# A change to a kernel

A Trainium2 kernel in Tile for eight cores. Each change is traced through the code before it is run; then its result is given, and at the end why.

## The inputs

From the reference program:

~~~python
D_MODEL = 1024
BATCH = 1
SEQ = 1024
DEPTH = 1
D_MIX = D_MODEL
ATT_HEADS = 8
ATT_HEAD_DIM = 64
ATT_WIDTH = ATT_HEADS * ATT_HEAD_DIM
DILATED_GROUPS = ((128, 1), (512, 4), (2048, 16))
ATT_BLOCK = 128
MLSTM_HEADS = 4
MLSTM_HEAD_DIM = 128
MLSTM_WIDTH = MLSTM_HEADS * MLSTM_HEAD_DIM
MLSTM_CHUNK = 64
MLSTM_CONV = 4
D_FF = 2816
FFN_CONV = 3
EPS = 1e-6
PROJ_WIDTH = 3 * ATT_WIDTH + 4 * MLSTM_WIDTH + 2 * MLSTM_HEADS
SPLITS = (ATT_WIDTH, 2 * ATT_WIDTH, 3 * ATT_WIDTH,
          3 * ATT_WIDTH + MLSTM_WIDTH, 3 * ATT_WIDTH + 2 * MLSTM_WIDTH,
          3 * ATT_WIDTH + 3 * MLSTM_WIDTH, 3 * ATT_WIDTH + 4 * MLSTM_WIDTH,
          3 * ATT_WIDTH + 4 * MLSTM_WIDTH + MLSTM_HEADS)
kernel_name = "hymba_dilated_mlstm_convffn"
_first_inputs = setup_float32
_narrow_inputs = setup_float32
~~~

The reference program's inputs, by name, type and shape, before any split over the cores:

~~~text
x: bfloat16 [1, 1024, 1024]
w_in: bfloat16 [1, 1024, 3592]
mlstm_conv_w: bfloat16 [1, 4, 1024]
mlstm_conv_b: bfloat16 [1, 1024]
mlstm_i_bias: bfloat16 [1, 4]
mlstm_f_bias: bfloat16 [1, 4]
att_out_norm_w: bfloat16 [1, 512]
mlstm_out_norm_w: bfloat16 [1, 512]
w_out: bfloat16 [1, 1024, 1024]
mixer_norm_w: bfloat16 [1, 1024]
ffn_norm_w: bfloat16 [1, 1024]
w_ffn_up: bfloat16 [1, 1024, 5632]
ffn_conv_w: bfloat16 [1, 3, 5632]
ffn_conv_b: bfloat16 [1, 5632]
w_ffn_down: bfloat16 [1, 2816, 1024]
final_norm_w: bfloat16 [1024]
~~~

## The kernel

This version passes the check below. Lines that stand in the diff are not repeated here, as marked.

~~~python
import math
from contextlib import ExitStack
import ml_dtypes
import numpy as np
import concourse.bass as bass
from concourse import mybir
ACTF = mybir.ActivationFunctionType
ALU = mybir.AluOpType
AX = mybir.AxisListType
BF = mybir.dt.bfloat16
F32 = mybir.dt.float32
GROUPS = [list(range(8))]
EPS = 1e-6
NEG = -1e30
def input_shard_spec():
    return {
        "mlstm_i_bias": (None, ("core_a", "core_b")),
        "mlstm_f_bias": (None, ("core_a", "core_b")),
    }
def _bf16_round(v):
    u = np.asarray(v, np.float32).view(np.uint32)
    r = ((u + 0x7FFF + ((u >> 16) & 1)) & 0xFFFF0000).astype(np.uint32)
    return r.view(np.float32)
def _bias_table():
    best = None
    for k in range(-400, 400):
        t = float(_bf16_round(np.float32(k / 256.0)))
        e = 0.0
        for m in (2.0, 3.0):
            e = max(e, abs(float(_bf16_round(np.float32(t + math.log(m)))) - (t + math.log(m))))
        if best is None or e < best[0]:
            best = (e, t)
    t = best[1]
    return [NEG, t, t + math.log(2.0), t + math.log(3.0)]
def _consts():
    tab = np.array(_bias_table(), np.float32)
    a = np.arange(128)
    q = np.zeros((128, 1024), np.float32)
    qt = np.zeros((128, 1024), np.float32)
    for c in range(8):
        d = (7 - c) * 128 + a[:, None] - a[None, :]
        cnt = ((d >= 0) & (d <= 128)).astype(int) + ((d >= 0) & (d <= 512) & (d % 4 == 0)) + ((d >= 0) & (d % 16 == 0))
        m = tab[cnt]
        q[:, c * 128:(c + 1) * 128] = m
        qt[:, c * 128:(c + 1) * 128] = m.T
    ident = np.eye(128, dtype=np.float32)
    sel = np.zeros((8, 8, 128), np.float32)
    for i in range(8):
        sel[i, i, :] = 1.0
    tri = np.triu(np.ones((8, 8), np.float32), 1)
    b = ml_dtypes.bfloat16
    cb = np.concatenate([ident, -ident, q, qt], axis=1).astype(b)
    return cb, ident, sel.reshape(8, 1024), tri
def kernel(tc, ins, outs):
    nc = tc.nc
    out = outs[0][0]
    x = ins["x"][0]
    w_in = ins["w_in"][0]
    w_out = ins["w_out"][0]
    w_up = ins["w_ffn_up"][0]
    w_dn = ins["w_ffn_down"][0]
    V_, S_, T_, G_ = nc.vector, nc.scalar, nc.tensor, nc.gpsimd
    ccb, cid, csel, ctri = _consts()
    cb_d = nc.inline_tensor(ccb, name="c_cb")
    id_d = nc.inline_tensor(cid, name="c_id")
    sel_d = nc.inline_tensor(csel, name="c_sel")
    tri_d = nc.inline_tensor(ctri, name="c_tri")
    pid = nc.partition_id()
    hid = pid // 2
    with ExitStack() as es:
        cp = es.enter_context(tc.sbuf_pool(name="cp", bufs=1))
        wk = es.enter_context(tc.sbuf_pool(name="wk", bufs=3))
        pp = es.enter_context(tc.psum_pool(name="pp", bufs=2))
        def bank(name):
            return pp.tile([128, 512], F32, name=name, tag="a", bufs=5)
        def small(shape, dt, name):
# ... lines 77 to 82 stand in the diff
        idb, nidb, bq, bqt = cbt[:, 0:128], cbt[:, 128:256], cbt[:, 256:1280], cbt[:, 1280:2304]
        vec = ct([64, 128], BF, "vec")
        vec2 = ct([8, 352], BF, "vec2")
        V_.memset(vec[:], 0.0)
        sy, ac = nc.sync, nc.scalar
        def load_x(i):
            sy.dma_start(X[:, i, :], x[i * 128:(i + 1) * 128, :])
        def load_w(eng, o, n, s):
            eng.dma_start(W[:, :, o:o + n], w_in[:, bass.ds(s, n)].rearrange("(k p) c -> p k c", p=128))
        load_x(0)
        ac.dma_start(vec[0:8, :], ins["mixer_norm_w"][0].rearrange("(k p) -> k p", p=128))
        sy.dma_start(cbt[:, 0:256], cb_d[:, 0:256])
# ... lines 95 to 109 stand in the diff
        tri = ct([8, 8], F32, "tri")
        sy.dma_start(tri[:], tri_d[:])
        cw = ins["mlstm_conv_w"][0].rearrange("j (e c) -> e j c", e=2)
# ... lines 113 to 129 stand in the diff
            sy.dma_start(vec2[4 * gv:4 * gv + 3, :], fw[:, bass.ds(gv * 2816 + pid * 352, 352)])
            sy.dma_start(vec2[4 * gv + 3:4 * gv + 4, :], fb[:, bass.ds(gv * 2816 + pid * 352, 352)])
        xown = ct([128, 1024], BF, "xown")
        for g in range(8):
            sy.dma_start(xown[g * 16:(g + 1) * 16, :], x[bass.ds(g * 128 + pid * 16, 16), :])
        WO = ct([128, 8, 1024], BF, "WO")
        sy.dma_start(WO[0:64], w_out[0:512, :].rearrange("(r p) c -> p r c", p=64))
        sy.dma_start(WO[64:128], w_out[512:1024, :].rearrange("(r p) c -> p r c", p=64))
        WU = ct([128, 8, 704], BF, "WU")
        sy.dma_start(WU[:, :, 0:352], w_up[:, bass.ds(pid * 352, 352)].rearrange("(k p) c -> p k c", p=128))
# ... lines 140 to 153 stand in the diff
        thO = ct([128, 8, 64], F32, "thO")
        Z = ct([128, 2, 8], F32, "Z")
# ... lines 156 to 215 stand in the diff
            gz = wk.tile([128, 2, 8], F32, name="gz", bufs=1)
            for u in range(2):
                V_.tensor_scalar(gz[:, u, :], Z[:, u, :], ibias[:, u:u + 1], None, op0=ALU.add)
            zf = gz[:, 1, :]
# ... lines 220 to 229 stand in the diff
            gr = wk.tile([8, 2, 128], F32, name="gr", bufs=1)
# ... lines 231 to 237 stand in the diff
            A = wk.tile([8, 128], F32, name="A", bufs=1)
# ... lines 239 to 255 stand in the diff
            Ac = wk.tile([128, 8], F32, name="Ac", bufs=1)
            V_.tensor_scalar(Ac[:], g5[:, 0, :], math.log(0.25 * 128 ** -0.5), None, op0=ALU.add)
            S_.activation(em[:, e * 4:e * 4 + 4], g5[:, 1, e * 4:e * 4 + 4], ACTF.Exp, scale=-1.0)
            Mb = bank("Mb")
            for l in range(4):
                i = e * 4 + l
                T_.matmul(Mb[:, l * 128:(l + 1) * 128], sel[:, i * 128:(i + 1) * 128], M[:], start=True, stop=True)
            for j in range(e * 4 + 4):
                lo = max(j * 128, e * 512)
                S_.activation(DT[:, j, lo:(e + 1) * 512], Mb[:, lo - e * 512:], ACTF.Exp, bias=Ac[:, j:j + 1], scale=-1.0)
# ... lines 266 to 274 stand in the diff
            T_.transpose(vp[:], vec[:], idb[0:64, 0:64])
# ... lines 276 to 300 stand in the diff
            n = (i + 1) * 128
            return [(c, min(c + 512, n)) for c in range(0, n, 512)]
        def att_tile(i):
            e, l = i // 4, i % 4
            n = (i + 1) * 128
            qs = slice(i * 128, (i + 1) * 128)
            prev = -3.0e38
            for (c, d) in chunks(i):
                Sb = bank("S")
                T_.matmul(Sb[:, 0:d - c], qT[:, qs], kT[:, c:d], start=True, stop=True)
                jk = wk.tile([128, 512], BF, name="jk", bufs=1)
                if d == n:
                    acc = m65[:, i, 64:65]
                else:
                    m1 = wk.tile([128, 1], F32, name="m1")
                    acc = m1[:]
                V_.tensor_tensor_reduce(out=jk[:, 0:d - c], in0=Sb[:, 0:d - c], in1=bq[:, 1024 - n + c:1024 - n + d],
                                        scale=1.0, scalar=prev, op0=ALU.add, op1=ALU.max, accum_out=acc)
                prev = acc
            yield
            mp = small([65, 128], F32, "mp")
            T_.matmul(mp[:], m65[:, i, :], nidb, start=True, stop=True)
            S_.copy(qT[64:65, qs], mp[64:65, :])
            yield
            PT = wk.tile([128, 8, 128], BF, name="PT", bufs=3)
            for (c, d) in chunks(i):
                ST = bank("ST")
                T_.matmul(ST[:, 0:d - c], idb, bqt[:, 1024 - n + c:1024 - n + d], start=True, stop=False)
                for j in range(c // 128, d // 128):
                    T_.matmul(ST[:, j * 128 - c:(j + 1) * 128 - c], kT[:, j * 128:(j + 1) * 128], qT[:, qs], start=False, stop=(j == d // 128 - 1))
                S_.activation(PT[:, c // 128:d // 128, :], ST[:, 0:d - c].rearrange("p (j t) -> p j t", t=128), ACTF.Exp)
            yield
            PM = wk.tile([128, 8, 128], BF, name="PM", bufs=2)
            for (c, d) in chunks(i):
                SM = bank("SM")
                for j in range(c // 128, d // 128):
                    T_.matmul(SM[:, j * 128 - c:(j + 1) * 128 - c], mqk[1][:, j * 128:(j + 1) * 128], mqk[0][:, qs], start=True, stop=True)
                V_.tensor_tensor(PM[:, c // 128:d // 128, :], SM[:, 0:d - c].rearrange("p (j t) -> p j t", t=128), DT[:, c // 128:d // 128, qs], ALU.mult)
            yield
            oa = small([128, 2, 65], F32, "oa")
            for j in range(i + 1):
                T_.matmul(oa[:, 0, :], PT[:, j, :], VV[:, j, 0, :], start=(j == 0), stop=(j == i))
            for j in range(i + 1):
                T_.matmul(oa[:, 1, :], PM[:, j, :], VV[:, j, 1, :], start=(j == 0), stop=(j == i))
            V_.tensor_copy(O4[e][:, l], oa[:])
# ... lines 346 to 352 stand in the diff
            d2 = wk.tile([128, 4, 2], F32, name="d2", bufs=1)
            V_.scalar_tensor_tensor(d2[:, :, 1], o[:, :, 1, 64], -1.0, em[:, e * 4:e * 4 + 4], op0=ALU.mult, op1=ALU.max)
            V_.tensor_tensor(d2[:, :, 1], o[:, :, 1, 64], d2[:, :, 1], ALU.max)
            V_.tensor_copy(d2[:, :, 0], o[:, :, 0, 64])
            V_.tensor_tensor(d2[:], d2[:], d2[:], ALU.mult)
# ... lines 358 to 368 stand in the diff
                (rv,) = cc.sems
                inc = cc.remote_dma_broadcast_einops(R1[e][:].bitcast(I32), Y[e][:].bitcast(I32), remote_sem=rv,
# ... lines 371 to 406 stand in the diff
                T_.matmul(po[:, dt * 64:(dt + 1) * 64], xown[:, ds_], idb[:, e * 64:(e + 1) * 64], start=(dt == 0), stop=False)
                for r in range(8):
                    T_.matmul(po[:, dt * 64:(dt + 1) * 64], WO[:, r, ds_], yT[:, r, :], start=False, stop=(r == 7 and dt == 7))
# ... lines 410 to 432 stand in the diff
                inc = cc.remote_dma_broadcast_einops(HT[e][:].rearrange("p r k t -> p r (k t)"), hT[e][:].rearrange("p k t -> p (k t)"),
                                                     remote_sem=rv, repeat="R p f -> S p R f")
                cc.wait_inc(rv, inc, acquire=[HT[e][:]])
        AR = ct([128, 9, 8, 64], BF, "AR", tag="W")
        RB = ct([128, 3, 8, 64], BF, "RB")
        AT = [[AR[:, 3 * e + c] for c in range(3)] for e in range(2)]
        RT = [[AR[:, 6 + c] for c in range(3)], [RB[:, c] for c in range(3)]]
        uc = ct([128, 6, 2], F32, "uc")
        def up(e, c):
            n = CN[c]
            ys = []
            for gv in range(2):
                pu = bank("pu")
                o = gv * 352 + c * 128
# ... lines 447 to 480 stand in the diff
            for c in range(3):
                n = CN[c]
                nc.sync.dma_start(WD[c][0:n], wdr[:, c * 128:c * 128 + n, :].rearrange("r p c -> p r c"))
        def down(e):
            pd = bank("pd")
            for c in range(3):
                n = CN[c]
                for r in range(8):
# ... lines 489 to 560 stand in the diff
~~~

## The check

Each version is built for the chip and then run in the instruction-level simulator with its race detector on. The run must end, and the outputs must be finite and agree with the reference within bounds. A version can fail by a data race, a semaphore race, a deadlock, NaN or inf, wrong values, a read of memory that it has not written, or a refusal by the build. The simulator fills memory that was never written with NaN and refuses most reads of bytes that still belong to an earlier tile. Tile gives a tile its slot at its first write; tiles of one tag take their slots in the order in which the code first writes them, while other ready work may be reordered; a deadlock over slots is found when the kernel is built.

## Change 1, to the kernel above

~~~diff
--- before.py
+++ after.py
@@ -77,6 +77,10 @@
             return pp.tile(shape, dt, name=name, tag="s", bufs=3)
         def ct(shape, dt, name, tag=None):
             return cp.tile(shape, dt, name=name, tag=tag or name)
+        mhalf = ct([128, 8], F32, "mhalf")
+        V_.memset(mhalf[:], -0.5)
+        warm = ct([128, 1], F32, "warm")
+        S_.activation(warm[:], mhalf[:, 0:1], ACTF.Exp)
         X = ct([128, 8, 1024], BF, "X")
         W = ct([128, 8, 578], BF, "W")
         cbt = ct([128, 2304], BF, "cbt")
@@ -95,15 +99,17 @@
         load_x(1)
         load_w(ac, 384, 64, 1024 + pid * 64)
         load_w(ac, 448, 64, 2560 + pid * 64)
+        load_x(2)
         load_w(ac, 512, 64, 3072 + pid * 64)
+        load_x(3)
         load_w(sy, 576, 1, 3584 + hid)
         load_w(sy, 577, 1, 3588 + hid)
-        load_x(2)
-        load_x(3)
+        idf = ct([128, 128], F32, "idf")
+        sy.dma_start(idf[:], id_d[:])
         load_w(sy, 0, 64, pid * 64)
         load_w(sy, 64, 64, 512 + pid * 64)
-        idf = ct([128, 128], F32, "idf")
-        sy.dma_start(idf[:], id_d[:])
+        load_w(sy, 128, 128, 1536 + hid * 128)
+        load_w(sy, 256, 128, 2048 + hid * 128)
         ibias = ct([128, 2], BF, "ibias")
         sy.dma_start(ibias[:, 0:1], ins["mlstm_i_bias"][0:1, 0:1].to_broadcast([128, 1]))
         sy.dma_start(ibias[:, 1:2], ins["mlstm_f_bias"][0:1, 0:1].to_broadcast([128, 1]))
@@ -113,17 +119,18 @@
         sy.dma_start(vec[24:28, :], cw[0, :, bass.ds(hid * 128, 128)])
         sy.dma_start(vec[28:32, :], cw[1, :, bass.ds(hid * 128, 128)])
         sy.dma_start(vec[32:34, :], ins["mlstm_conv_b"][0].rearrange("(e c) -> e c", e=2)[:, bass.ds(hid * 128, 128)])
-        load_w(sy, 128, 128, 1536 + hid * 128)
-        load_w(sy, 256, 128, 2048 + hid * 128)
-        sy.dma_start(cbt[:, 256:1280], cb_d[:, 256:1280])
         sel = ct([8, 1024], F32, "sel")
         sy.dma_start(sel[:], sel_d[:])
+        load_x(4)
+        load_x(5)
+        sy.dma_start(cbt[:, 256:1280], cb_d[:, 256:1280])
+        load_x(6)
+        load_x(7)
         sy.dma_start(cbt[:, 1280:], cb_d[:, 1280:])
-        for i in range(4, 8):
-            load_x(i)
         sy.dma_start(vec[8:16, :], ins["ffn_norm_w"][0].rearrange("(k p) -> k p", p=128))
         sy.dma_start(vec[16:24, 0:64], ins["att_out_norm_w"][0].rearrange("(k p) -> k p", p=64))
         sy.dma_start(vec[16:24, 64:128], ins["mlstm_out_norm_w"][0].rearrange("(k p) -> k p", p=64))
+        sy.dma_start(vec[40:48, :], ins["final_norm_w"][:].rearrange("(k p) -> k p", p=128))
         fw = ins["ffn_conv_w"][0]
         fb = ins["ffn_conv_b"]
         for gv in range(2):
@@ -140,14 +147,10 @@
         sy.dma_start(WU[:, :, 352:704], w_up[:, bass.ds(2816 + pid * 352, 352)].rearrange("(k p) c -> p k c", p=128))
         wdr = w_dn.rearrange("(r q) c -> r q c", q=352)
         CN = (128, 128, 96)
-        FN = ct([64, 1024], BF, "FN")
-        sy.dma_start(FN[:], ins["final_norm_w"][:].unsqueeze(0).to_broadcast([64, 1024]))
-        mhalf = ct([128, 8], F32, "mhalf")
-        V_.memset(mhalf[:], -0.5)
-        onesf = ct([64, 128], F32, "onesf")
+        onesf = ct([128, 128], F32, "onesf")
         V_.memset(onesf[:], 1.0)
-        ones1 = ct([128, 1], BF, "ones1")
-        V_.memset(ones1[:], 1.0)
+        onesb = ct([128, 128], BF, "onesb")
+        V_.memset(onesb[:], 1.0)
         xT = [ct([128, 8, 512], BF, f"xT{e}") for e in range(2)]
         VV = ct([128, 8, 2, 65], BF, "VV")
         V_.memset(VV[:, :, :, 64:65], 1.0)
@@ -156,60 +159,82 @@
         V_.memset(Z[:], 0.0)
         qT = ct([65, 1024], BF, "qT")
         kT = ct([65, 1024], BF, "kT")
-        V_.memset(kT[64:65, :], 1.0)
-        V_.memset(qT[64:65, :], 0.0)
+        G_.memset(kT[64:65, :], 1.0)
+        G_.memset(qT[64:65, :], 0.0)
         m65 = ct([128, 8, 65], BF, "m65")
-        V_.memset(m65[:], 0.0)
+        G_.memset(m65[:], 0.0)
         zero8 = ct([8, 128], F32, "zero8")
         V_.memset(zero8[:], 0.0)
         pm = ct([1, 9], F32, "pm")
         V_.memset(pm[:], 0.0)
+        I32 = mybir.dt.int32
+        def rsqrt(dst, v, shape, iters=3, twice=None):
+            p, n = shape
+            b = wk.tile([128, n], F32, name=f"nb{n}", bufs=1)
+            y = wk.tile([128, n], F32, name=f"ny{n}", bufs=1)
+            t = wk.tile([128, n], F32, name=f"nt{n}", bufs=1)
+            bi, yy, tt = b[0:p].bitcast(I32), y[0:p], t[0:p]
+            V_.tensor_scalar(bi, v.bitcast(I32), 1, None, op0=ALU.logical_shift_right)
+            V_.tensor_scalar(yy.bitcast(I32), bi, -1.0, float(0x5F3759DF), op0=ALU.mult, op1=ALU.add)
+            for it in range(iters):
+                V_.tensor_tensor(tt, yy, yy, ALU.mult)
+                V_.scalar_tensor_tensor(tt, tt, -0.5, v, op0=ALU.mult, op1=ALU.mult)
+                last = it == iters - 1
+                V_.scalar_tensor_tensor(dst if last else yy, tt, 1.5, yy, op0=ALU.add, op1=ALU.mult)
+                if last and twice is not None:
+                    V_.scalar_tensor_tensor(twice, tt, 1.5, yy, op0=ALU.add, op1=ALU.mult)
         V0 = ct([128, 8], F32, "V0")
         vp = small([128, 8], BF, "vp0")
         T_.transpose(vp[:], vec[0:8, :], idb[0:8, 0:8])
         V_.tensor_copy(V0[:], vp[:])
-        def fold(lo, hi):
+        def fold(eng, lo, hi):
             for k in range(8):
-                V_.tensor_scalar(W[:, k, lo:hi], W[:, k, lo:hi], V0[:, k:k + 1], None, op0=ALU.mult)
+                eng.tensor_scalar(W[:, k, lo:hi], W[:, k, lo:hi], V0[:, k:k + 1], None, op0=ALU.mult)
+        ssx = ct([128, 8], F32, "ssx")
+        rsx = ct([128, 8], F32, "rsx")
+        rsh = ct([128, 8], F32, "rsh")
+        rsB = [ct([128, 512], F32, f"rsB{e}", tag="rsB") for e in range(2)]
         def x_tile(i):
             e, l = i // 4, i % 4
-            sq = wk.tile([128, 1024], BF, name="sq", bufs=1)
-            ss = wk.tile([128, 1], F32, name="ss", bufs=8)
-            S_.activation(sq[:], X[:, i, :], ACTF.Square, accum_out=ss[:])
-            rs = wk.tile([128, 1], F32, name="rs", bufs=8)
-            V_.tensor_scalar(rs[:], ss[:], 1.0 / 1024, EPS, op0=ALU.mult, op1=ALU.add)
-            G_.tensor_tensor(rs[:], rs[:], mhalf[:, 0:1], ALU.pow)
-            xn = wk.tile([128, 1024], BF, name="xn", bufs=2)
-            V_.tensor_scalar(xn[:], X[:, i, :], rs[:], None, op0=ALU.mult)
             tp = small([128, 8, 128], BF, "tp")
             for k in range(8):
-                T_.transpose(tp[:, k, :], xn[:, k * 128:(k + 1) * 128], idb)
+                T_.transpose(tp[:, k, :], X[:, i, k * 128:(k + 1) * 128], idb)
             if e == 0:
                 V_.tensor_copy(xT[e][:, :, l * 128:(l + 1) * 128], tp[:])
             else:
                 S_.copy(xT[e][:, :, l * 128:(l + 1) * 128], tp[:])
-            yield
+            sq = wk.tile([128, 1024], BF, name="sq", bufs=1)
+            S_.activation(sq[:], X[:, i, :], ACTF.Square, accum_out=ssx[:, i:i + 1])
+            if i % 2 == 1:
+                c = slice(i - 1, i + 1)
+                V_.tensor_scalar(ssx[:, c], ssx[:, c], 1.0 / 1024, EPS, op0=ALU.mult, op1=ALU.add)
+                rsqrt(rsx[:, c], ssx[:, c], (128, 2))
+                V_.tensor_scalar(rsh[:, c], rsx[:, c], 0.5, None, op0=ALU.mult)
+        def tok_scale(e):
+            p = bank("rp")
+            for l in range(4):
+                dg = wk.tile([128, 128], F32, name="dg", bufs=2)
+                V_.tensor_scalar(dg[:], idf[:], rsx[:, e * 4 + l:e * 4 + l + 1], None, op0=ALU.mult)
+                T_.matmul(p[:, l * 128:(l + 1) * 128], onesf[:], dg[:], start=True, stop=True)
+            S_.copy(rsB[e][:], p[:])
         def tm_tile(i):
             e, l = i // 4, i % 4
             tm = small([128, 194], F32, "tm")
             for k in range(8):
                 T_.matmul(tm[:], xT[e][:, k, l * 128:(l + 1) * 128], W[:, k, 384:578], start=(k == 0), stop=(k == 7))
-            V_.tensor_copy(VV[:, i, :, 0:64], tm[:, 0:128].rearrange("p (u c) -> p u c", u=2))
-            S_.activation(thO[:, i, :], tm[:, 128:192], ACTF.Tanh, scale=0.5)
-            V_.tensor_copy(Z[:, :, i:i + 1], tm[:, 192:194].unsqueeze(2))
-            yield
+            r = rsx[:, i:i + 1]
+            V_.tensor_scalar(Z[:, :, i:i + 1], tm[:, 192:194].unsqueeze(2), r, None, op0=ALU.mult)
+            V_.tensor_scalar(VV[:, i, :, 0:64], tm[:, 0:128].rearrange("p (u c) -> p u c", u=2), r, None, op0=ALU.mult)
+            S_.activation(thO[:, i, :], tm[:, 128:192], ACTF.Tanh, scale=rsh[:, i:i + 1])
         def proj(p, e, lo, hi):
             for k in range(8):
                 T_.matmul(p[:], W[:, k, lo:hi], xT[e][:, k, :], start=(k == 0), stop=(k == 7))
-                if k == 3:
-                    yield
         def qk(e):
             p = bank("pq")
-            yield from proj(p, e, 0, 128)
+            proj(p, e, 0, 128)
             sl = slice(e * 512, (e + 1) * 512)
-            S_.activation(qT[0:64, sl], p[0:64, :], ACTF.Identity, scale=0.125)
-            V_.tensor_copy(kT[0:64, sl], p[64:128, :])
-            yield
+            V_.scalar_tensor_tensor(qT[0:64, sl], p[0:64, :], 0.125, rsB[e][0:64, :], op0=ALU.mult, op1=ALU.mult)
+            V_.tensor_tensor(kT[0:64, sl], p[64:128, :], rsB[e][64:128, :], ALU.mult)
         DT = ct([128, 8, 1024], BF, "DT")
         em = ct([128, 8], F32, "em")
         def gates(e):
@@ -220,10 +245,19 @@
             ga = wk.tile([128, 8], F32, name="ga", bufs=1)
             V_.scalar_tensor_tensor(ga[:], zf, -1.0, zf, op0=ALU.mult, op1=ALU.min)
             S_.activation(ga[:], ga[:], ACTF.Exp)
-            S_.activation(ga[:], ga[:], ACTF.Ln, bias=1.0)
+            y0 = wk.tile([128, 8], F32, name="y0", bufs=1)
+            V_.tensor_scalar(y0[:], ga[:], -0.251, 0.94, op0=ALU.mult, op1=ALU.add)
+            V_.tensor_tensor(y0[:], y0[:], ga[:], ALU.mult)
+            ey = wk.tile([128, 8], F32, name="ey", bufs=1)
+            S_.activation(ey[:], y0[:], ACTF.Exp)
+            nd = wk.tile([128, 2, 8], F32, name="nd", bufs=1)
+            V_.scalar_tensor_tensor(nd[:, 0, :], ga[:], 1.0, ey[:], op0=ALU.add, op1=ALU.subtract)
+            V_.scalar_tensor_tensor(nd[:, 1, :], ga[:], 1.0, ey[:], op0=ALU.add, op1=ALU.add)
+            V_.reciprocal(nd[:, 1, :], nd[:, 1, :])
+            V_.tensor_tensor(nd[:, 0, :], nd[:, 0, :], nd[:, 1, :], ALU.mult)
+            V_.scalar_tensor_tensor(y0[:], nd[:, 0, :], 2.0, y0[:], op0=ALU.mult, op1=ALU.add)
             lf = wk.tile([128, 8], F32, name="lf", bufs=1)
-            V_.scalar_tensor_tensor(lf[:], zf, 0.0, ga[:], op0=ALU.min, op1=ALU.subtract)
-            yield
+            V_.scalar_tensor_tensor(lf[:], zf, 0.0, y0[:], op0=ALU.min, op1=ALU.subtract)
             g1 = small([8, 2, 128], F32, "g1")
             T_.transpose(g1[:, 0, :], lf[:], idf[:])
             T_.transpose(g1[:, 1, :], gz[:, 0, :], idf[:])
@@ -231,7 +265,6 @@
             V_.tensor_copy(gr[:], g1[:])
             F = wk.tile([8, 128], F32, name="F", bufs=1)
             V_.tensor_tensor_scan(F[:], gr[:, 0, :], zero8[:], 0.0, ALU.add, ALU.add)
-            yield
             g2 = small([8, 1], F32, "g2")
             T_.matmul(g2[:], tri[:], F[:, 127:128], start=True, stop=True)
             V_.tensor_scalar(F[:], F[:], g2[:], None, op0=ALU.add)
@@ -239,17 +272,14 @@
             V_.tensor_tensor(A[:], gr[:, 1, :], F[:], ALU.subtract)
             M = wk.tile([8, 128], F32, name="M", bufs=1)
             V_.tensor_tensor_scan(M[:], zero8[:], A[:], 0.0, ALU.add, ALU.max)
-            yield
             g3 = small([1, 8], F32, "g3")
             T_.transpose(g3[:], M[:, 127:128], idf[0:8, 0:8])
             V_.tensor_tensor_scan(pm[:, 1:9], zero8[0:1, 0:8], g3[:], 0.0, ALU.add, ALU.max)
-            yield
             g4 = small([8, 1], F32, "g4")
             T_.transpose(g4[:], pm[:, 0:8], idf[0:1, 0:1])
             V_.tensor_scalar(M[:], M[:], g4[:], None, op0=ALU.max)
             fm = wk.tile([8, 128], F32, name="fm", bufs=1)
             V_.tensor_tensor(fm[:], F[:], M[:], ALU.add)
-            yield
             g5 = small([128, 2, 8], F32, "g5")
             T_.transpose(g5[:, 0, :], A[:], idf[0:8, 0:8])
             T_.transpose(g5[:, 1, :], fm[:], idf[0:8, 0:8])
@@ -266,9 +296,9 @@
                 if j >= e * 4:
                     d = DT[:, j, j * 128:(j + 1) * 128]
                     G_.affine_select(d, d, pattern=[[1, 128]], compare_op=ALU.is_ge, fill=0.0, base=0, channel_multiplier=-1)
-            yield
         mqk = [ct([128, 1024], BF, f"mqk{u}") for u in range(2)]
-        carry = [ct([128, 3], F32, f"mc{u}") for u in range(2)]
+        UH = ct([128, 2, 515], F32, "UH")
+        V_.memset(UH[:, :, 0:3], 0.0)
         VC = ct([128, 10], F32, "VC")
         def conv_weights():
             vp = small([128, 64], BF, "vp1")
@@ -276,25 +306,24 @@
             V_.tensor_copy(VC[:], vp[:, 24:34])
         def mixconv(e, u):
             p = bank("pc")
-            yield from proj(p, e, 128 + u * 128, 256 + u * 128)
+            proj(p, e, 128 + u * 128, 256 + u * 128)
             w = lambda j: VC[:, 4 * u + j:4 * u + j + 1]
+            U = UH[:, u, :]
+            if e == 1:
+                V_.tensor_copy(U[:, 0:3], U[:, 512:515])
+            V_.tensor_tensor(U[:, 3:515], p[:], rsB[e][:], ALU.mult)
             y = wk.tile([128, 512], F32, name="y")
-            S_.activation(y[:], p[:], ACTF.Identity, scale=w(3), bias=VC[:, 8 + u:9 + u])
+            S_.activation(y[:], U[:, 3:515], ACTF.Identity, scale=w(3), bias=VC[:, 8 + u:9 + u])
             for s in range(1, 4):
-                if u == 0:
-                    V_.scalar_tensor_tensor(y[:, s:], p[:, 0:512 - s], w(3 - s), y[:, s:], op0=ALU.mult, op1=ALU.add)
+                if u == 1 and s == 3:
+                    tp_ = wk.tile([128, 512], F32, name="tap", bufs=2)
+                    S_.activation(tp_[:], U[:, 0:512], ACTF.Identity, scale=w(0))
+                    G_.tensor_tensor(y[:], y[:], tp_[:], ALU.add)
                 else:
-                    tp_ = wk.tile([128, 512], F32, name="tap", bufs=2)
-                    S_.activation(tp_[:, 0:512 - s], p[:, 0:512 - s], ACTF.Identity, scale=w(3 - s))
-                    G_.tensor_tensor(y[:, s:], y[:, s:], tp_[:, 0:512 - s], ALU.add)
-                if e == 1:
-                    V_.scalar_tensor_tensor(y[:, 0:s], carry[u][:, 3 - s:3], w(3 - s), y[:, 0:s], op0=ALU.mult, op1=ALU.add)
-            if e == 0:
-                V_.tensor_copy(carry[u][:], p[:, 509:512])
+                    V_.scalar_tensor_tensor(y[:], U[:, 3 - s:515 - s], w(3 - s), y[:], op0=ALU.mult, op1=ALU.add)
             th = wk.tile([128, 512], F32, name="th", bufs=2)
             S_.activation(th[:], y[:], ACTF.Tanh, scale=0.5)
             V_.scalar_tensor_tensor(mqk[u][:, e * 512:(e + 1) * 512], th[:], 1.0, y[:], op0=ALU.add, op1=ALU.mult)
-            yield
         O4 = [ct([128, 4, 2, 65], F32, f"O4{e}") for e in range(2)]
         Y = [ct([128, 4, 130], BF, f"Y{e}") for e in range(2)]
         def chunks(i):
@@ -346,7 +375,7 @@
             yield
         def epilogue(e):
             o = O4[e]
-            sq = wk.tile([128, 4, 2, 64], F32, name="osq", bufs=1)
+            sq = wk.tile([128, 4, 2, 64], F32, name="osq", tag="tap", bufs=2)
             S_.activation(sq[:], o[:, :, :, 0:64], ACTF.Square)
             s2 = wk.tile([128, 4, 2], F32, name="s2", bufs=1)
             V_.tensor_reduce(s2[:], sq[:], axis=AX.X, op=ALU.add)
@@ -358,11 +387,10 @@
             V_.scalar_tensor_tensor(d2[:], d2[:], 64 * EPS, s2[:], op0=ALU.mult, op1=ALU.add)
             ra = wk.tile([128, 4], F32, name="ra", bufs=1)
             V_.tensor_scalar(ra[:], d2[:, :, 0], 1.0 / 64, None, op0=ALU.mult)
-            G_.tensor_tensor(ra[:], ra[:], mhalf[:, 0:4], ALU.pow)
+            rsqrt(ra[:], ra[:], (128, 4))
             V_.scalar_tensor_tensor(Y[e][:, :, 64:128], thO[:, e * 4:e * 4 + 4, :], 1.0, o[:, :, 1, 0:64], op0=ALU.add, op1=ALU.mult)
             V_.tensor_scalar(Y[e][:, :, 128:130].bitcast(F32), d2[:, :, 1:2], 1.0 / 128, None, op0=ALU.mult)
             V_.tensor_tensor(Y[e][:, :, 0:64], o[:, :, 0, 0:64], ra[:].unsqueeze(2).to_broadcast([128, 4, 64]), ALU.mult)
-        I32 = mybir.dt.int32
         R1 = [ct([64, 8, 130], BF, f"R1{e}") for e in range(2)]
         def exchange1(e):
             with tc.collective(replica_groups=GROUPS, shared_outs=[R1[e][:]], sems=1) as cc:
@@ -371,36 +399,38 @@
                                                      rearrange="R (S p) i f -> S (i p) R f", sizes={"S": 8, "p": 16})
                 cc.wait_inc(rv, inc, acquire=[R1[e][:]])
         VB = ct([128, 16], F32, "VB")
+        FNc = ct([128, 8], F32, "FNc")
         VF = [ct([128, 8], F32, f"VF{c}") for c in range(3)]
         def late_columns():
             vp = small([128, 64], BF, "vp2")
             T_.transpose(vp[:], vec[:], idb[0:64, 0:64])
             V_.tensor_copy(VB[:], vp[:, 8:24])
             V_.tensor_scalar(VB[64:128, 8:16], VB[64:128, 8:16], 0.5, None, op0=ALU.mult)
+            V_.tensor_copy(FNc[:], vp[:, 40:48])
+            for k in range(8):
+                G_.tensor_scalar(WU[:, k, :], WU[:, k, :], VB[:, k:k + 1], None, op0=ALU.mult)
             for c in range(3):
                 n = CN[c]
                 vp = small([128, 8], BF, "vp3")
                 T_.transpose(vp[0:n, :], vec2[:, c * 128:c * 128 + n], idb[0:8, 0:8])
                 V_.tensor_copy(VF[c][0:n, :], vp[0:n, :])
-        hres = [ct([128, 8, 64], F32, f"h{e}") for e in range(2)]
+        hres = [ct([128, 8, 64], F32, f"h{e}", tag=f"O4{e}") for e in range(2)]
         hT = [ct([128, 8, 64], BF, f"hT{e}") for e in range(2)]
         HT = [ct([128, 8, 8, 64], BF, f"HT{e}", tag=f"xT{e}") for e in range(2)]
         def outproj(e):
             r1 = R1[e]
             sp = r1[:, :, 128:130].bitcast(F32).rearrange("p (h u) o -> p h (u o)", u=2)
-            rs4 = wk.tile([64, 4, 2], F32, name="rs4", bufs=1)
-            V_.tensor_tensor(rs4[:, :, 0:1], sp[:, :, 0:1], sp[:, :, 1:2], ALU.add)
-            G_.tensor_tensor(rs4[:, :, 0:1], rs4[:, :, 0:1], mhalf[0:64, 0:4].unsqueeze(2), ALU.pow)
-            V_.tensor_copy(rs4[:, :, 1:2], rs4[:, :, 0:1])
+            rs4 = wk.tile([64, 4], F32, name="rs4", bufs=1)
+            V_.tensor_tensor(rs4[:].unsqueeze(2), sp[:, :, 0:1], sp[:, :, 1:2], ALU.add)
+            rs8 = wk.tile([64, 4, 2], F32, name="rs8", bufs=1)
+            rsqrt(rs8[:, :, 0], rs4[:], (64, 4), twice=rs8[:, :, 1])
             V_.tensor_tensor(r1[:, :, 64:128], r1[:, :, 64:128],
-                             rs4[:].rearrange("p h u -> p (h u)").unsqueeze(2).to_broadcast([64, 8, 64]), ALU.mult)
-            yield
+                             rs8[:].rearrange("p h u -> p (h u)").unsqueeze(2).to_broadcast([64, 8, 64]), ALU.mult)
             yp = small([128, 8, 64], BF, "yp")
             for r in range(8):
                 T_.transpose(yp[:, r, :], r1[:, r, 0:128], idb[0:64, 0:64])
             yT = wk.tile([128, 8, 64], BF, name="yT", bufs=1)
             V_.tensor_tensor(yT[:], yp[:], VB[:, 8:16].unsqueeze(2).to_broadcast([128, 8, 64]), ALU.mult)
-            yield
             po = bank("po")
             for dt in range(8):
                 ds_ = slice(dt * 128, (dt + 1) * 128)
@@ -410,23 +440,15 @@
             po3 = po[:].rearrange("p (d t) -> p d t", t=64)
             sq = wk.tile([128, 8, 64], BF, name="hsq", bufs=1)
             S_.activation(sq[:], po3, ACTF.Square)
-            V_.tensor_copy(hres[e][:], po3)
-            yield
-            st = small([64, 1], F32, "st")
+            st = small([128, 64], F32, "st")
             for dt in range(8):
-                T_.matmul(st[:], sq[:, dt, :], ones1[:], start=(dt == 0), stop=(dt == 7))
-            hw = wk.tile([128, 8, 64], F32, name="hw", tag="osq", bufs=1)
-            V_.tensor_tensor(hw[:], po3, VB[:, 0:8].unsqueeze(2).to_broadcast([128, 8, 64]), ALU.mult)
-            hr = wk.tile([64, 1], F32, name="hr")
-            V_.tensor_scalar(hr[:], st[:], 1.0 / 1024, EPS, op0=ALU.mult, op1=ALU.add)
-            G_.tensor_tensor(hr[:], hr[:], mhalf[0:64, 0:1], ALU.pow)
-            rd = wk.tile([64, 64], F32, name="rd", bufs=1)
-            V_.tensor_scalar(rd[:], idf[0:64, 0:64], hr[:], None, op0=ALU.mult)
-            yield
-            rb = small([128, 64], F32, "rb")
-            T_.matmul(rb[:], onesf[:], rd[:], start=True, stop=True)
-            V_.tensor_tensor(hT[e][:], hw[:], rb[:].unsqueeze(1).to_broadcast([128, 8, 64]), ALU.mult)
-            yield
+                T_.matmul(st[:], onesb[:], sq[:, dt, :], start=(dt == 0), stop=(dt == 7))
+            hv = wk.tile([128, 64], F32, name="hv", bufs=1)
+            V_.tensor_scalar(hv[:], st[:], 1.0 / 1024, EPS, op0=ALU.mult, op1=ALU.add)
+            rb = wk.tile([128, 64], F32, name="rb", bufs=1)
+            rsqrt(rb[:], hv[:], (128, 64), iters=2)
+            V_.tensor_tensor(hT[e][:], po3, rb[:].unsqueeze(1).to_broadcast([128, 8, 64]), ALU.mult)
+            S_.copy(hres[e][:], po3)
         def exchange2(e):
             with tc.collective(replica_groups=GROUPS, shared_outs=[HT[e][:]], sems=1) as cc:
                 (rv,) = cc.sems
@@ -447,34 +469,31 @@
                 for k in range(8):
                     T_.matmul(pu[0:n, :], WU[:, k, o:o + n], HT[e][:, :, k, :].rearrange("d r (i p) -> d i r p", p=16),
                               start=(k == 0), stop=(k == 7))
-                    if k == 3:
-                        yield
                 w = lambda j: VF[c][0:n, 4 * gv + j:4 * gv + j + 1]
                 u = uc[0:n, 2 * c + gv, :]
                 y = wk.tile([128, 512], F32, name="y")
                 S_.activation(y[0:n, :], pu[0:n, :], ACTF.Identity, scale=w(2), bias=w(3))
-                for s in range(1, 3):
-                    V_.scalar_tensor_tensor(y[0:n, s:], pu[0:n, 0:512 - s], w(2 - s), y[0:n, s:], op0=ALU.mult, op1=ALU.add)
+                yb = wk.tile([128, 512], BF, name="yb", bufs=4)
+                for s in (1, 2):
+                    d = y if s == 1 else yb
+                    V_.scalar_tensor_tensor(d[0:n, s:], pu[0:n, 0:512 - s], w(2 - s), y[0:n, s:], op0=ALU.mult, op1=ALU.add)
                     if e == 1:
-                        V_.scalar_tensor_tensor(y[0:n, 0:s], u[:, 2 - s:2], w(2 - s), y[0:n, 0:s], op0=ALU.mult, op1=ALU.add)
+                        V_.scalar_tensor_tensor(d[0:n, 0:s], u[:, 2 - s:2], w(2 - s), y[0:n, 0:s], op0=ALU.mult, op1=ALU.add)
                 if e == 0:
+                    V_.tensor_copy(yb[0:n, 0:2], y[0:n, 0:2])
                     V_.tensor_copy(u, pu[0:n, 510:512])
-                ys.append(y)
-                if gv == 0:
-                    yield
-            sg = wk.tile([128, 512], F32, name="th", bufs=2)
+                ys.append(yb)
+            sg = wk.tile([128, 512], BF, name="sg", bufs=2)
             S_.activation(sg[0:n, :], ys[0][0:n, :], ACTF.Silu)
             nat = lambda t: t[0:n, :].rearrange("q (i s p) -> q i s p", i=4, s=8)
             V_.tensor_tensor(AT[e][c][0:n].rearrange("q s (i p) -> q i s p", p=16), nat(sg), nat(ys[1]), ALU.mult)
         def ffn_up(e):
-            for c in range(3):
-                yield from up(e, c)
-                n = CN[c]
-                with tc.collective(replica_groups=GROUPS, shared_outs=[RT[e][c][0:n]], sems=1) as cc:
-                    (rv,) = cc.sems
-                    inc = cc.remote_dma_broadcast_einops(RT[e][c][0:n], AT[e][c][0:n], remote_sem=rv, rearrange="R q S t -> S q R t")
-                    cc.wait_inc(rv, inc, acquire=[RT[e][c][0:n]])
-                yield
+            with tc.collective(replica_groups=GROUPS, shared_outs=[RT[e][c][0:CN[c]] for c in range(3)], sems=3, stream="up") as cc:
+                for c in range(3):
+                    up(e, c)
+                    n = CN[c]
+                    inc = cc.remote_dma_broadcast_einops(RT[e][c][0:n], AT[e][c][0:n], remote_sem=cc.sems[c], rearrange="R q S t -> S q R t")
+                    cc.wait_inc(cc.sems[c], inc, acquire=[RT[e][c][0:n]])
         OA = [ct([64, 8, 1024], BF, f"OA{e}", tag=("DT", "WO")[e]) for e in range(2)]
         WD = [ct([128, 8, 1024], BF, f"WD{c}", tag=("WD0", "WD1", "X")[c]) for c in range(3)]
         def load_wd():
@@ -489,72 +508,78 @@
                     for dt in range(8):
                         T_.matmul(pd[:, dt * 64:(dt + 1) * 64], WD[c][0:n, r, dt * 128:(dt + 1) * 128], RT[e][c][0:n, r, :],
                                   start=(c == 0 and r == 0 and dt == 0), stop=(c == 2 and r == 7 and dt == 7))
-                    yield
             f = wk.tile([128, 8, 64], F32, name="f", tag="tap", bufs=2)
             V_.tensor_tensor(f[:], pd[:].rearrange("p (d t) -> p d t", t=64), hres[e][:], ALU.add)
-            fs = wk.tile([64, 2], F32, name="fs")
-            fts = []
-            for hf in range(2):
-                ft = bank("ft")
-                for dt in range(4):
-                    T_.transpose(ft[0:64, dt * 128:(dt + 1) * 128], f[:, hf * 4 + dt, :], idf[:])
-                fq = wk.tile([64, 512], BF, name="fq", bufs=2)
-                S_.activation(fq[:], ft[0:64, :], ACTF.Square, accum_out=fs[:, hf:hf + 1])
-                fts.append(ft)
-            fr = wk.tile([64, 1], F32, name="fr")
-            V_.tensor_tensor(fr[:], fs[:, 0:1], fs[:, 1:2], ALU.add)
-            V_.tensor_scalar(fr[:], fr[:], 1.0 / 1024, EPS, op0=ALU.mult, op1=ALU.add)
-            G_.tensor_tensor(fr[:], fr[:], mhalf[0:64, 0:1], ALU.pow)
-            O = wk.tile([64, 1024], BF, name="O", tag="PM", bufs=2)
-            for hf in range(2):
-                sl = slice(hf * 512, (hf + 1) * 512)
-                V_.scalar_tensor_tensor(O[:, sl], fts[hf][0:64, :], fr[:], FN[:, sl], op0=ALU.mult, op1=ALU.mult)
-            with tc.collective(replica_groups=GROUPS, shared_outs=[OA[e][:]], sems=1) as cc:
+            sq = wk.tile([128, 8, 64], BF, name="hsq", bufs=1)
+            S_.activation(sq[:], f[:], ACTF.Square)
+            fs = small([64, 1], F32, "fs")
+            for dt in range(8):
+                T_.matmul(fs[:], sq[:, dt, :], onesb[:, 0:1], start=(dt == 0), stop=(dt == 7))
+            fb_ = wk.tile([128, 8, 64], BF, name="fb", tag="yT", bufs=1)
+            V_.tensor_tensor(fb_[:], f[:], FNc[:].unsqueeze(2).to_broadcast([128, 8, 64]), ALU.mult)
+            ft = small([64, 8, 128], BF, "ft")
+            for dt in range(8):
+                T_.transpose(ft[:, dt, :], fb_[:, dt, :], idb)
+            fv = wk.tile([64, 1], F32, name="fv", bufs=1)
+            V_.tensor_scalar(fv[:], fs[:], 1.0 / 1024, EPS, op0=ALU.mult, op1=ALU.add)
+            fr = wk.tile([64, 1], F32, name="fr", bufs=1)
+            rsqrt(fr[:], fv[:], (64, 1))
+            O = wk.tile([64, 8, 128], BF, name="O", tag="PM", bufs=2)
+            S_.activation(O[:, 0:4], ft[:, 0:4], ACTF.Identity, scale=fr[:])
+            V_.tensor_scalar(O[:, 4:8], ft[:, 4:8], fr[:], None, op0=ALU.mult)
+            with tc.collective(replica_groups=GROUPS, shared_outs=[OA[e][:]], sems=1, stream="out") as cc:
                 (rv,) = cc.sems
-                inc = cc.remote_dma_broadcast_einops(OA[e][:], O[:], remote_sem=rv, repeat="R p f -> S p R f")
+                inc = cc.remote_dma_broadcast_einops(OA[e][:], O[:].rearrange("p d t -> p (d t)"), remote_sem=rv, repeat="R p f -> S p R f")
                 cc.wait_inc(rv, inc, acquire=[OA[e][:]])
             ov = out.rearrange("(e i r p) c -> e i p r c", e=2, i=4, r=8)
             for i in range(4):
                 (nc.sync if i % 2 == 0 else nc.scalar).dma_start(ov[e, i], OA[e][i * 16:(i + 1) * 16])
-            yield
-        tasks = {}
-        def go(*names):
-            for nm in names:
-                cnt = None
-                if "*" in nm:
-                    nm, cnt = nm.split("*")
-                    cnt = 99 if cnt == "" else int(cnt)
-                if nm not in tasks:
-                    k, *args = nm.split(".")
-                    tasks[nm] = makers[k](*[int(v) for v in args])
-                for _ in range(cnt or 1):
-                    if next(tasks[nm], "end") == "end":
-                        break
-        makers = {"tp": x_tile, "tm": tm_tile, "pq": qk, "pc": mixconv, "g": gates, "at": att_tile,
-                  "op": outproj, "up": ffn_up, "dn": down}
-        with tc.manual_schedule(engines={mybir.EngineType.PE}):
-            go("tp.0")
-            fold(384, 578)
-            go("tp.1", "tm.0", "tp.2", "tm.1", "tp.3", "tm.2", "tm.3")
-            fold(0, 384)
-            conv_weights()
-            go("g.0", "pq.0*2", "g.0", "pc.0.0", "g.0", "pc.0.0", "g.0", "pc.0.1", "g.0", "pc.0.1", "tp.4", "g.0")
-            go("at.0", "at.1", "tp.5", "at.0*2", "at.2", "tm.4", "at.1*2", "at.3", "tp.6", "tm.5", "at.2*2", "tp.7", "tm.6",
-               "at.0", "tm.7", "at.1", "at.0", "at.3*2")
-            load_wd()
-            go("g.1", "at.2", "at.1", "pq.1*2", "at.3", "at.2", "at.3")
-            epilogue(0)
-            exchange1(0)
-            late_columns()
-            go("g.1", "pc.1.0", "g.1", "pc.1.0", "g.1", "pc.1.1", "g.1", "pc.1.1", "g.1")
-            go("at.4", "at.5", "op.0", "at.4*2", "op.0", "at.6", "at.5*2", "op.0", "at.4", "op.0", "at.7", "at.4", "at.6*2", "op.0")
-            exchange2(0)
-            go("at.5*2", "at.7", "at.6*2", "at.7", "up.0", "at.7", "up.0", "at.7")
-            epilogue(1)
-            exchange1(1)
-            go("up.0*5", "op.1", "op.1", "up.0", "op.1", "up.0", "op.1", "up.0", "op.1")
-            exchange2(1)
-            go("up.0*")
-            go("dn.0*24")
-            go("up.1*")
-            go("dn.0*", "dn.1*")
+        hp = tc.high_priority
+        def attend(tiles):
+            gens = {i: att_tile(i) for i in tiles}
+            a = tiles[0]
+            for i, st in ((0, 1), (1, 1), (0, 2), (2, 1), (1, 2), (0, 1), (3, 1), (2, 2), (1, 1), (0, 1), (3, 2), (2, 1), (1, 1), (3, 1), (2, 1), (3, 1)):
+                for _ in range(st):
+                    next(gens[a + i])
+        for i in range(4):
+            x_tile(i)
+        fold(V_, 384, 578)
+        fold(G_, 0, 384)
+        for i in range(4):
+            tm_tile(i)
+        with hp():
+            gates(0)
+        tok_scale(0)
+        conv_weights()
+        qk(0)
+        mixconv(0, 0)
+        mixconv(0, 1)
+        for i in (4, 6):
+            x_tile(i)
+            x_tile(i + 1)
+            tm_tile(i)
+            tm_tile(i + 1)
+        tok_scale(1)
+        load_wd()
+        attend(range(0, 4))
+        epilogue(0)
+        exchange1(0)
+        with hp():
+            gates(1)
+        late_columns()
+        qk(1)
+        mixconv(1, 0)
+        mixconv(1, 1)
+        with hp():
+            outproj(0)
+        exchange2(0)
+        attend(range(4, 8))
+        epilogue(1)
+        exchange1(1)
+        ffn_up(0)
+        with hp():
+            outproj(1)
+        exchange2(1)
+        down(0)
+        ffn_up(1)
+        down(1)
~~~

### Trace

**Step 1. Hunks in order.**
- Setup: `mhalf` moves up; `warm` is new. X, W, `idf`, `sel` and `cbt` loads are reordered. `vec[40:48]` receives `final_norm_w`.
- Constants: `FN` and `ones1` go; `onesf` grows to 128 rows; `onesb` is new. Three memsets move to GpSimd.
- New `rsqrt`, `ssx`, `rsx`, `rsh`, and `rsB` (two tiles, one tag, one slot).
- `x_tile` transposes raw X; `tok_scale`, `tm_tile`, `qk` and `mixconv` apply the row scale later. `UH` replaces `carry`.
- `gates`: Ln gives way to a polynomial and one correction.
- `osq` moves to tag `tap`, `hres` to `O4{e}`, `fb` to `yT`. `WU` is folded by `VB`.
- `up` ends in bf16 `yb`; `ffn_up` opens one collective with three semaphores on stream "up"; `down` is rebuilt, with stream "out".
- The PE manual schedule goes; plain calls, `hp()` and `attend` remain.

**Step 2. Is any function still a generator that is now called plainly?** The yields are removed from `x_tile`, `tm_tile`, `proj`, `qk`, `gates` (six), `mixconv`, `outproj`, `up`, `ffn_up` and `down`. A leftover would make the call do nothing; the hunks and the printed lines between them show none. `att_tile` keeps five. In `attend`, tile 0 gets 1+2+1+1 = 5, and so do tiles 1, 2 and 3. Each fifth `next` stops on the last yield, after `V_.tensor_copy(O4[e][:, l], oa[:])`, so no StopIteration arises.

**Step 3. Does `rsqrt` compute the root?** The shift is on int32 views; then `-1.0 * bi + 0x5F3759DF` runs in fp32. The skill's Vector engine page says integers are exact only below 2^24, so the seed loses some low bits, about 2^-17 of the mantissa. That is harmless beside a 3.4% seed error. The update is y(1.5 − 0.5vy²): errors go 3e-2, 1.7e-3, 5e-6, then fp32 level. `iters=2` stops near 5e-6. For `rsqrt(ra[:], ra[:], ...)`, v is last read before `dst` is written. `twice` reads `tt` and `yy`, neither touched by `dst`. With n=4 and p=64 the scratch is sliced `[0:p]`, and only those rows are read.

**Step 4. Is the scale available to each reader?** At i=1, columns 0:2 of `ssx` are complete and `rsx[:, 0:2]` is written; i=3 does 2:4; i=7 does 6:8. `tm_tile(0)` runs after `x_tile(3)`, and `tm_tile(6)` after `x_tile(7)`. `tok_scale(1)` follows `x_tile(7)`. Its matmul has `onesf` stationary and a diagonal moving, so every partition of column t gets rsx of token t. Four start=True matmuls share a bank, but each is a complete group on its own columns, so cleared bits lose nothing.

**Step 5. Can `rsB[1]` overwrite `rsB[0]` early?** The readers of `rsB[0]` are `qk(0)` and both `mixconv(0, u)`, all written before `tok_scale(1)`. The slot is released in code order; no cycle. In `qk`, the k product takes PSUM from partition 64 and `rsB[e][64:128]`, with one PSUM input as the rule demands.

**Step 6. Convolutions.** For e=0, `UH[:, :, 0:3]` is zero. For e=1, `U[:, 512:515]` is copied to 0:3 before 3:515 is rewritten; the copy is on VectorE, as is the rewrite, and Tile tracks both. At s=3 the window is 0:512 with w(0); at s=1, 2:514 with w(2). In `up`, `yb[2:]` comes from s=2; for e=0 `yb[0:2]` is copied from `y`, which already holds tap 1; for e=1 the s=2 line writes 0:2 from `u[:, 0:2]`. All 512 columns are written before Silu.

**Step 7. Gates.** a = exp(−|z|) lies in (0, 1]. At a=1, y0 = 0.689 against 0.6931; at a=0.5, 0.407 against 0.405. The correction 2(x−e^y)/(x+e^y) has cubic error, so about 1e-8 from the formula itself, beside the error of ScalarE's `Exp` table in e^y. For small a the seed is off by 0.06a, which the same term repairs. The tiles `nd`, `ey` and `y0` are all written before they are read.

**Step 8. Folds.** All columns of W are loaded above `fold`: 0:64, 64:128, 128:256, 256:384, 384:578. The GpSimd fold touches SBUF only. `VB[:, 0:8]` is vec rows 8:16, the ffn norm, so scaling `WU[:, k, :]` replaces `hw`. `FNc` reads `vp[:, 40:48]`, which is the new load.

**Step 9. Output.** `st` through `onesb` gives the token sum on all partitions. `fs` is [64,1]. `ft` is 8×128×2 = 2048 bytes, one bank, with bf16 transposes. ScalarE reads `ft[:, 0:4]` and VectorE `ft[:, 4:8]`: could the bank collide? The skill's PSUM page makes two reads of one bank × quadrant a collision. Tile's bank tracker serialises two engines on one tensor's bank, so an order exists.

**Step 10. Slots and space.** `hres[e]` follows the last O4 read in `epilogue(e)`. `WD[2]` follows the X reads of `x_tile(7)`. AR follows `mixconv(1, 1)`. In `attend`, PT3 needs PT0, whose reads stand in the fifth step of tile 0, earlier; PM2 needs PM0, and PM3 needs PM1, likewise. `OA[0]` follows DT's last read. Each release is written before the allocation it serves, so code order itself is a feasible schedule. PSUM is 5+3 = 8 banks.

SBUF in bytes: the cp pool gives 167,980 (five 16,384 tags are 81,920; xT 16,384; WU 11,264; W 9,248; UH 4,120; and the rest). The wk pool gives about 41,740 (y 6,144, PT 6,144, four tags of 4,096, and the rest). The total is near 209,720 against about 212,800, about 3 KiB spare; rounding some fifty small tiles should stay below that.

**Step 11. Collectives.** Can a wait inside `ffn_up` block the peers' sends? Send c precedes wait c in every core's code, and each c has its own semaphore, so late increments of c=0 cannot meet c=1's wait. RT[0] lies in AR planes 6–8, AT[0] in 0–2, AT[1] in 3–5, RT[1] in RB; no plane is both source and target. The builder's treatment of `stream` and of compute inside the block is not visible; the Trainium skill does not say.

**Step 12. Forecast.** No fault was found on the printed lines. The riskiest new access is `rsB[1]` in the slot of `rsB[0]`, closed by `tok_scale(1)` standing after `mixconv(0, 1)`. Residual doubt lies in the long collective on its own stream and the tight SBUF. The expectation is a pass.

Verdict before the run: it passes the check (chance of passing: 75 in 100).

### Result

The version passed the check.

## Why change 1 passed

A near version read memory that it had not written, or went out of bounds:

~~~text
concourse.bass_interp.WorkerFailure: Worker process crashed during simulation: 1 (exit code 1), 2 (exit code 1), 3 (exit code 1), 4 (exit code 1), 5 (exit code 1), 6 (exit code 1), 7 (exit code 1), 8 (exit code 1)
Worker 1 raised RuntimeError: Attempt to read data for sbuf tensor rsx_202 (id: 34) accessed memory that's uninitialized
(The other workers' errors are in this exception's `raised`, and on stderr.)
~~~

From that version to this one:

~~~diff
--- before.py
+++ after.py
@@ -555,7 +555,9 @@
         mixconv(0, 0)
         mixconv(0, 1)
-        for i in range(4, 8):
+        for i in (4, 6):
             x_tile(i)
+            x_tile(i + 1)
             tm_tile(i)
+            tm_tile(i + 1)
         tok_scale(1)
         load_wd()
~~~

The weakest place is the row scale. `x_tile` computes `rsx` only in `if i % 2 == 1`, two columns at a time through `c = slice(i - 1, i + 1)`, while `tm_tile(i)` reads its own column, `r = rsx[:, i:i + 1]`. An even tile's column is therefore written by the next odd `x_tile`.

In the passing version the loop `for i in (4, 6):` calls `x_tile(i)` and `x_tile(i + 1)` before either `tm_tile`. Columns 4:6 are written before `tm_tile(4)` reads column 4, and columns 6:8 before `tm_tile(6)` reads column 6. The first half is safe because all four `x_tile` calls precede the first `tm_tile`.

The near version ran `x_tile(i)` then `tm_tile(i)` over `range(4, 8)`. There `tm_tile(4)` reads column 4 while `x_tile(5)`, its writer, comes later in code order. Tile orders a read after writes already traced, so no dependency can supply the value. The message names `rsx_202` as uninitialized. It gives no column; the read is likely column 4, by the `Z` or `VV` scaling in `tm_tile(4)`.

The deciding rule, write before first read in code order, comes from the code and the message. On a chip that read would use whatever bytes were there (not run).

The trace in hindsight. The forecast was right. Step 4 decided it: it found that `rsx` is made in pairs and placed `tm_tile(6)` after `x_tile(7)`. It lists i=1, 3 and 7 but leaves out i=5, which writes columns 4:6, and `tm_tile(4)`, the first reader that the near version broke. Step 12 ranks `rsB[1]` as the riskiest access, while the near run shows it was the `rsx` pairing. Step 10's rounding allowance was a guess about the builder, and step 11 left its treatment of `stream` open; the pass settles both for this build and simulator. Step 11's worry about a blocking wait also closes because `cc.wait_inc` by default executes nothing itself; it gates later accesses to the acquired buffers, among other things.

To carry over. When a per-tile scale is computed in pairs on the odd call, check each even tile's first reader against the odd call that writes its column, in every loop that interleaves the two.
